# A change to a kernel

A Trainium2 kernel in Tile. Each change is traced through the code before it is run; then its result is given, and at the end why.

## The inputs

From the reference program:

~~~python
D_MODEL = 1024
BATCH = 1
SEQ = 1024
DEPTH = 1
DEC_BATCH = 8
DEC_SEQ = 8
PAST_LEN = 8192
PAGE_SIZE = 128
MIX_WIDTH = D_MODEL
A_GROUPS = 4
A_WIDTH = MIX_WIDTH // 2
A_CH = A_WIDTH // A_GROUPS
CHUNK = 128
R_HEADS = 4
R_WIDTH = MIX_WIDTH - A_WIDTH
R_DK = R_WIDTH // R_HEADS
R_DV = R_WIDTH // R_HEADS
RET_CHUNK = 128
ROPE_BASE = 10000.0
IN_WIDTH = 2 * A_WIDTH + 4 * R_WIDTH
N_MEM = 256
CA_HEADS = 4
CA_DH = D_MODEL // CA_HEADS
PEER_HEADS = 8
PEER_KEYS = 128
PEER_EXPERTS = PEER_KEYS * PEER_KEYS
PEER_TOPK = 16
PEER_DKEY = 256
PEER_DHALF = PEER_DKEY // 2
PEER_BLOCK = 128
ALPHA = (2 * DEPTH) ** 0.25
BETA = (8 * DEPTH) ** -0.25
LN_EPS = 1e-5
kernel_name = 'hybrid_gmlp_retention_peer_step'
_first_inputs = setup_inputs
_narrow_inputs = setup_inputs
~~~

The reference program's inputs, by name, type and shape:

~~~text
x_prompt: float32 [1, 1024, 1024]
x_sample: float32 [8, 8, 1024]
mem_prompt: float32 [1, 256, 1024]
cache_mem_k: float32 [1, 8, 256, 4, 256]
cache_mem_v: float32 [1, 8, 256, 4, 256]
state_ret: float32 [1, 8, 4, 128, 128]
w_in: float32 [1, 1024, 3072]
w_s: float32 [1, 4, 128, 128]
b_s: float32 [1, 4, 128]
gate_ln_g: float32 [1, 4, 128]
gate_ln_b: float32 [1, 4, 128]
ret_gn_g: float32 [1, 4, 128]
ret_gn_b: float32 [1, 4, 128]
w_o: float32 [1, 1024, 1024]
ln1_g: float32 [1, 1024]
ln1_b: float32 [1, 1024]
ca_wq: float32 [1, 1024, 1024]
ca_wk: float32 [1, 1024, 1024]
ca_wv: float32 [1, 1024, 1024]
ca_wo: float32 [1, 1024, 1024]
ln2_g: float32 [1, 1024]
ln2_b: float32 [1, 1024]
peer_wq: float32 [1, 1024, 2048]
peer_subkeys: float32 [1, 8, 2, 128, 128]
peer_u: float32 [1, 16384, 1024]
peer_v: float32 [1, 16384, 1024]
ln3_g: float32 [1, 1024]
ln3_b: float32 [1, 1024]
~~~

## The kernel

This version passes the check below. Parts that the changes do not touch are left out, as marked.

~~~python
from contextlib import ExitStack
import numpy as np
import concourse.bass as bass
import concourse.tile as tile
from concourse import mybir
from concourse._compat import with_exitstack
F32 = mybir.dt.float32
F32R = mybir.dt.float32r
I32 = mybir.dt.int32
U32 = mybir.dt.uint32
AF = mybir.ActivationFunctionType
ALU = mybir.AluOpType
AX = mybir.AxisListType
D = 1024
# ... lines 15 to 30 stand in the diff
NEG = -3.0e38
def rows(t):
    return 64 if t == SMP else 128
C_OFF = {}
def _consts():
    f = np.float32
    i = np.arange(128, dtype=np.float64)
# ... lines 38 to 66 left out
    put("bm", (bb[:, None] == np.arange(8)[None]) * 1.0)
    put("iota", np.tile(np.arange(128.0)[None], (128, 1)))
    put("i16", np.tile(np.arange(16.0)[None], (128, 1)))
    return np.concatenate(cols, 1)
CONST = _consts()
# ... lines 72 to 98 stand in the diff
    pg = ctx.enter_context(tc.tile_pool(name="pg", bufs=1))
    pc = ctx.enter_context(tc.tile_pool(name="pc", bufs=1, space=bass.MemoryType.PSUM))
    dr = ctx.enter_context(tc.tile_pool(name="dr", bufs=1, space=bass.MemoryType.DRAM))
    fctx = ExitStack()
    sb = fctx.enter_context(tc.tile_pool(name="sb", bufs=1))
    ps = fctx.enter_context(tc.tile_pool(name="ps", bufs=1, space=bass.MemoryType.PSUM))
    def T(shape, tag, bufs=1, dt=F32):
        return sb.tile(shape, dt, name=tag, tag=tag, bufs=bufs)
    def TG(shape, tag, bufs=1, dt=F32):
        return pg.tile(shape, dt, name=tag, tag=tag, bufs=bufs)
    def MM():
        return ps.tile([128, 512], F32, name="mm", tag="mm", bufs=3)
    def SM():
        return ps.tile([128, 512], F32, name="sm", tag="sm", bufs=3)
    def bc(ap1d, n, P=128):
        return bass.AP(tensor=ap1d.tensor, offset=ap1d.offset, ap=[[0, P], [1, n]])
    cst = TG([128, CONST.shape[1]], "cst")
    nc.scalar.dma_start(cst, a["const"])
    def C(name, P=128):
        o, n = C_OFF[name]
        return cst[:P, o:o + n]
# ... lines 120 to 127 stand in the diff
    maskv_s = C("mask_s").rearrange("p (h i) -> p h i", h=4)
    seq = []
    plan = []
    for bi, batch in enumerate(BATCHES):
        for name, n in (("w_in", 6), ("wk", 2), ("wv", 2), ("w_o", 2), ("wq", 2), ("wo", 2), ("pq", 4)):
            if name in ("wk", "wv") and bi:
# ... lines 134 to 147 stand in the diff
    nc.vector.memset(mhalf, -0.5)
    def load_small():
        nc.scalar.dma_start(wsT, a["wsT"])
# ... lines 151 to 153 left out
        nc.vector.tensor_tensor(wsT, wsT, C("tri").unsqueeze(1).to_broadcast([128, 4, 128]), op=ALU.mult)
        nc.vector.tensor_tensor(wsS, wsS, C("tri_s", 64).unsqueeze(1).to_broadcast([64, 4, 64]), op=ALU.mult)
        nc.vector.memset(S, 0.0)
    done = {}
    st = {}
    def stats(src, P, n, tag):
# ... lines 160 to 163 left out
        mv = TG([128, 4], "mv_" + tag, 3)
# ... lines 165 to 170 left out
        nc.scalar.activation(out, src, AF.Identity, bias=mv[:P, 3:4], scale=mv[:P, 2:3])
    def transposes(src, P, n):
        p = SM()
        for j in range(n):
            nc.tensor.transpose(p[:, j * P:(j + 1) * P], src[:P, j * 128:(j + 1) * 128], ident[:P, :P])
        return p
    def post_gate(t, c, p, gl):
        P = rows(t)
        uv = T([128, 512], "g1", 3)
        nc.scalar.activation(uv[:P], p[:P], AF.Gelu_apprx_tanh)
        van = uv[:, 256:512]
        for j in range(2):
            g = 2 * c + j
            mv = stats(uv[:P, 256 + j * 128:384 + j * 128], P, 128, "g")
            norm(van[:P, j * 128:(j + 1) * 128], uv[:P, 256 + j * 128:384 + j * 128], mv, P)
        nc.vector.tensor_mul(van[:P], van[:P], gl[:P, 0, :])
        nc.vector.tensor_add(van[:P], van[:P], gl[:P, 1, :])
        if t == SMP:
            nc.scalar.dma_start(a["gv_out"][:, c * 256:(c + 1) * 256], van[:64])
        yield
        m = SM()
        w, b = (wsS, bsS) if t == SMP else (wsT, bsT)
        for j in range(2):
            g = 2 * c + j
            nc.tensor.matmul(m[:P, j * 128:(j + 1) * 128], lhsT=w[:, g, :], rhs=van[:P, j * 128:(j + 1) * 128],
                             start=True, stop=True)
        for j in range(2):
            g = 2 * c + j
            nc.vector.scalar_tensor_tensor(st["cat", t][:P, g * 128:(g + 1) * 128], m[:P, j * 128:(j + 1) * 128],
                                           b[:, g:g + 1], uv[:P, j * 128:(j + 1) * 128], op0=ALU.add, op1=ALU.mult)
        yield
    def post_ret(t, h, p, gl):
# ... lines 203 to 209 stand in the diff
        nc.scalar.activation(th[:P], p[:P, 384:512], AF.Tanh, scale=0.5)
        co, si = st["rot", t][:P, 0:64], st["rot", t][:P, 64:128]
        tm = T([128, 2, 2, 64], "rt", 1)
        for j, dst, sc in ((0, q, qdv[:P, kind, h:h + 1]), (1, k, 128.0 ** -0.5)):
            x1 = p[:P, j * 128:j * 128 + 64]
            x2 = p[:P, j * 128 + 64:j * 128 + 128]
# ... lines 216 to 218 left out
            stt(dst[:, 0:64], x1, sc, co, op0=ALU.mult, op1=ALU.mult)
            stt(dst[:, 64:128], x2, sc, co, op0=ALU.mult, op1=ALU.mult)
            nc.vector.tensor_sub(dst[:, 0:64], dst[:, 0:64], tm[:P, j, 0, :])
            nc.vector.tensor_add(dst[:, 64:128], dst[:, 64:128], tm[:P, j, 1, :])
        nc.vector.scalar_tensor_tensor(sg, th[:P], 1.0, p[:P, 384:512], op0=ALU.add, op1=ALU.mult)
        nc.scalar.activation(kd, k, AF.Copy, scale=kdv[:P, kind, h:h + 1])
        yield
# ... lines 226 to 243 stand in the diff
        im = T([128, 128], "im", 2)
        nc.vector.tensor_mul(im[:P, :P], ip[:P, :P], (maskv_s if smp else maskv)[:P, h, :])
        yield
        op = SM()
        nc.tensor.matmul(op[:P, :128], lhsT=im[:P, :P], rhs=v, start=True, stop=False)
        if smp:
            for b in range(8):
                nc.tensor.matmul(op[:P, :128], lhsT=dg[:, b * 64:b * 64 + 64], rhs=S8[:, b, :],
# ... lines 252 to 263 stand in the diff
            nc.tensor.matmul(kv[:, :128], lhsT=kd, rhs=v, start=True, stop=True)
            nc.vector.scalar_tensor_tensor(S[:, h, :], S[:, h, :], GAM[h] ** 128, kv[:, :128], op0=ALU.mult,
                                           op1=ALU.add)
            if t == NT - 1:
                nc.scalar.dma_start(a["rp_out"][h], S[:, h, :])
        mv = stats(op[:P, :128], P, 128, "r")
        on = T([128, 128], "on", 1)
        norm(on[:P], op[:P, :128], mv, P)
        nc.vector.tensor_mul(on[:P], on[:P], gl[:P, 0, :128])
        nc.vector.tensor_add(on[:P], on[:P], gl[:P, 1, :128])
# ... lines 274 to 287 stand in the diff
    def xslice(t):
        return a["xs"] if t == SMP else a["xp"][t * 128:(t + 1) * 128, :]
    def post_res(t, c, p, key, res, which):
# ... lines 291 to 297 stand in the diff
                st["pre", t] = st.pop((res, t))
        pre = st["pre", t]
        h = pre[:P, c * 512:(c + 1) * 512]
        nc.vector.scalar_tensor_tensor(h, h, ALPHA, p[:P], op0=ALU.mult, op1=ALU.add)
        if c == 0:
            yield
            return
        del st["pre", t]
# ... lines 306 to 313 stand in the diff
            done["x2", t] = x2
        else:
            st[key, t] = pre
# ... lines 317 to 323 stand in the diff
        for j, n in enumerate("gb"):
            nc.sync.dma_start(g[:, j, :], bc(a[f"ln{which}_{n}"], 1024))
        st["ln", which] = g
    def softmax(sc, P):
# ... lines 328 to 334 stand in the diff
        nc.vector.reciprocal(mx[:P, 2:4], mx[:P, 2:4])
        for j in range(2):
            nc.vector.tensor_scalar(p[:P, j * 256:(j + 1) * 256], p[:P, j * 256:(j + 1) * 256], mx[:P, 2 + j:3 + j], None,
                                    op0=ALU.mult)
# ... lines 339 to 354 stand in the diff
        tp = transposes(pr[:P], P, 4)
# ... lines 356 to 391 stand in the diff
                                     start=b == 0 and j == 0, stop=b == 7 and j == 1)
        pr = softmax(sc, 64)
        tp = transposes(pr[:64], 64, 4)
        pT = T([128, 4, 128], "g4", 2)
        nc.scalar.activation(pT[:, :, :64], tp[:, :256].rearrange("p (a b) -> p a b", a=4), AF.Copy)
        cp = SM()
# ... lines 398 to 404 stand in the diff
                                     start=b == 0 and mb == 0, stop=b == 7 and mb == 1)
# ... lines 406 to 412 stand in the diff
        dn = t in DT
        if c == 0:
            st["eid", t] = T([128, 2, 128], "eid", 2)
            if dn:
                done["gw", t] = T([128, 128], "gwd", 2)
            else:
                done["gw", t] = TG([128, 128], "gw", NFL)
                done["ix", t] = TG([128, 128], "ix", NFL, I32)
                done["ixT", t] = TG([128, 128], "ixT", NFL, I32)
        q = T([128, 512], "g1", 3)
# ... lines 423 to 436 stand in the diff
        si = T([128, 4, 16], "si", 2, U32)
        for j in range(4):
            x = s[:P, j * 128:(j + 1) * 128]
# ... lines 440 to 456 left out
        fi = T([128, 2, 16], "fi", 2, U32)
        for j in range(2):
            x = cd[:P, j]
            nc.vector.max(fv[:P, j, 0:8], x)
            nc.vector.max_index(fi[:P, j, 0:8], fv[:P, j, 0:8], x)
            nc.vector.match_replace(x, fv[:P, j, 0:8], x, NEG)
            nc.vector.max(fv[:P, j, 8:16], x)
            nc.vector.max_index(fi[:P, j, 8:16], fv[:P, j, 8:16], x)
        yield
        ab = T([128, 2, 2, 16], "ab", 2, U32)
        nc.vector.tensor_scalar(ab[:P, 0], fi[:P], 4, None, op0=ALU.logical_shift_right)
        nc.vector.tensor_scalar(ab[:P, 1], fi[:P], 15, None, op0=ALU.bitwise_and)
        abf = T([128, 2, 2, 16], "abf", 2)
        nc.vector.tensor_copy(abf[:P], ab[:P])
# ... lines 471 to 477 stand in the diff
            for j in range(2):
                nc.vector.tensor_tensor(oh[:P, j], oh[:P, j], siv[:, w, j, :].unsqueeze(1).to_broadcast([P, 16, 16]),
                                        op=ALU.mult)
            nc.vector.tensor_reduce(ij[:P, w], oh[:P], axis=AX.X, op=ALU.add)
        eid = st["eid", t]
        if dn:
            nc.vector.tensor_copy(eid[:, :, c * 32:(c + 1) * 32].rearrange("p c (h e) -> p c h e", h=2), ij)
# ... lines 485 to 487 left out
            nc.vector.tensor_copy(done["ix", t][:P, c * 32:(c + 1) * 32], eid[:P, 0, c * 32:(c + 1) * 32])
# ... lines 489 to 495 left out
        for j in range(2):
            nc.vector.tensor_scalar(gw[:P, c * 32 + j * 16:c * 32 + j * 16 + 16],
                                    gw[:P, c * 32 + j * 16:c * 32 + j * 16 + 16], sm[:P, 2 + j:3 + j], None, op0=ALU.mult)
        done["u", t, c] = True
        yield
        if c == 3 and dn:
# ... lines 502 to 531 stand in the diff
            nc.tensor.transpose(tp[:, :P], eid[:P, 0, :], ident[:P, :P])
            nc.vector.tensor_copy(done["ixT", t][:, :P], tp[:, :P])
            done["v", t] = True
        yield
    active = []
    def add(t, g):
        active.append((t, g))
        step_all()
    def step_all():
        for e in list(active):
            try:
                next(e[1])
            except StopIteration:
                active.remove(e)
    def drain(t):
        while any(e[0] == t for e in active):
            step_all()
    def post_mem(which, c, mb, p):
        mk = T([128, 512], "g1", 3)
# ... lines 551 to 629 stand in the diff
    fin = [0]
    jobs = []
    vj = []
    for t in GT + [None]:
        uj = [("u", t, k) for k in range(128)] if t is not None else []
# ... lines 635 to 639 left out
    def finish(y, t, lg, lb):
        P = rows(t)
        mv = stats(y[:P], P, 1024, "y")
# ... lines 643 to 646 left out
    def dense():
        ctx2 = ctx.enter_context(ExitStack())
        pd = ctx2.enter_context(tc.tile_pool(name="pd", bufs=1))
        pp = ctx2.enter_context(tc.tile_pool(name="pp", bufs=1, space=bass.MemoryType.PSUM))
        def TD(shape, tag, bufs=1, dt=F32):
            return pd.tile(shape, dt, name=tag, tag=tag, bufs=bufs)
        def split(hi, lo, raw):
            nc.scalar.activation(hi, raw, AF.Copy)
# ... lines 655 to 703 stand in the diff
        def do_h(i):
            h, l = Uw.pop(i)
            p = pp.tile([128, nd * 128], F32, name="h", tag="h", bufs=2)
            for k in range(8):
                for j, (w, x) in enumerate(((h, xh), (h, xl), (l, xh))):
                    nc.tensor.matmul(p, lhsT=w[:, k, :], rhs=x[:, k, :], start=k == 0 and j == 0, stop=k == 7 and j == 2)
                if k % 2 and k < 7:
# ... lines 711 to 724 stand in the diff
            split_v(i)
            yield 1.35
        for f in range(NB // FB):
            for i in range((f + 1) * FB, (f + 2) * FB):
                if i < NB:
                    yield from do_h(i)
                    split_u(i + 2)
                    yield 1.35
            for n, t in enumerate(DT):
# ... lines 734 to 743 left out
                for j in range(2):
                    y = acc[n][:, j * 512:(j + 1) * 512]
# ... lines 746 to 752 stand in the diff
                if n == nd - 1:
                    for b in range(FB):
                        del A[f * FB + b], Vw[f * FB + b]
                        split_v((f + 1) * FB + b)
                yield 1.4
    def main():
        yield from front()
        fctx.close()
        yield from dense()
    def gathers():
        Z = TG([128, 8, 64], "Z")
        nc.vector.memset(Z, 0.0)
        bufs = {}
# ... lines 766 to 769 left out
        fl = {}
        def use(m):
# ... lines 772 to 782 left out
            else:
                c, r = i // 32, i % 32
                if i == 0:
                    tp = pc.tile([128, 512], F32, name="cb", tag="cb", bufs=2)
                    nc.tensor.transpose(tp[:, :P], hd[t][:P], ident[:P, :P])
                    wT[t] = TG([128, 128], "wT", 1)
                    nc.vector.tensor_copy(wT[t][:, :P], tp[:, :P])
                    comb[t] = [pc.tile([128, 512], F32, name="cb", tag="cb", bufs=2) for _ in range(2)]
                z = (r % 2) * 4
                if c == 0:
                    nc.vector.tensor_copy(Z[:, z:z + P // 32, 31], wT[t][:, :P].rearrange("p (c r) -> p r c", r=32)[:, r, :])
                for n in range(2):
# ... lines 795 to 801 stand in the diff
                    y = fl.pop(t)
                    lg, lb = TG([128, 1024], "gbuf", NG), TG([128, 1024], "gbuf", NG)
                    nc.sync.dma_start(lg, bc(a["ln3_g"], 1024))
                    nc.sync.dma_start(lb, bc(a["ln3_b"], 1024))
                    for n in range(2):
                        nc.vector.scalar_tensor_tensor(y[:P, n * 512:(n + 1) * 512], y[:P, n * 512:(n + 1) * 512], ALPHA,
                                                       comb[t][n][:P], op0=ALU.mult, op1=ALU.add)
# ... lines 809 to 832 left out
    while gens:
# ... lines 834 to 836 left out
        except StopIteration:
            del gens[n]
            continue
        if d is None:
            clocks[n] = max([clocks[o] for o in gens if o != n]) + 1e-3
# ... lines 842 to 849 stand in the diff
    from concourse.bass_utils import run_bass_kernel_spmd as _run
    x = {k: np.asarray(v) for k, v in inp.items()}
    w_in = x["w_in"][0]
    A = np.arange(1024).reshape(2, 4, 128)
    R = np.arange(1024, 3072).reshape(4, 4, 128)
    cols = np.concatenate([np.concatenate([A[0, 2 * c], A[0, 2 * c + 1], A[1, 2 * c], A[1, 2 * c + 1]]) for c in range(2)]
                          + [R[:, h].reshape(-1) for h in range(4)])
    ins = {
# ... lines 858 to 869 left out
        "wsS": np.tile(x["w_s"][0][:, :8, :8], (1, 8, 8)).transpose(2, 0, 1),
        "bsT": x["b_s"][0].T,
        "bsS": np.tile(x["b_s"][0][:, :8], (1, 8)).T,
# ... lines 873 to 899 left out
~~~

## The check

Each version is built for the chip and then run in the instruction-level simulator with its race detector on. The run must end, and the outputs must be finite and agree with the reference within bounds. A version can fail by a data race, a semaphore race, a deadlock, NaN or inf, wrong values, a read of memory that it has not written, or a refusal by the build. The simulator fills memory that was never written with NaN and refuses most reads of bytes that still belong to an earlier tile. Tile gives a tile its slot at its first write; tiles of one tag take their slots in the order in which the code first writes them, while other ready work may be reordered; a deadlock over slots is found when the kernel is built. The race detector takes semaphore waits and drains, with what follows from them, as order. Queue order serves between TensorE's matmuls and transposes, except in the row-tile case below; on another engine it does not order a compute instruction's write after an earlier compute instruction's read, whatever the distance. It also counts as data races, when nothing orders them, two engines on one PSUM bank and 32-partition quadrant, reads included; two matmuls from different row tiles of one tiling mode into one bank and quadrant; and two Pool instructions in which different Q7 cores both read or both write the same 16 partitions, the cores being counted from each operand's start partition. A wait on an engine's compute instruction covers its earlier compute instructions. Most reads of SBUF or PSUM bytes last written under another tensor's name are refused, padding included.

## Change 1, to the kernel above

~~~diff
--- before.py
+++ after.py
@@ -15,16 +15,21 @@
 NT = 8
 SMP = 8
 KB = 8
-QK = 1
+GK = 4
 ALPHA = 2.0 ** 0.25
 EPS = 1e-5
 GAM = [1.0 - 2.0 ** (-5.0 - h) for h in range(4)]
-BATCHES = [[0], [1, 2], [3, 8], [4, 5], [6, 7]]
-NWB = 8
-NG = 10
-LAG = 7
-NFL = 5
-GT = [0, 1, 2, 3, 8]
+BATCHES = [[0, 1], [2, 4, 8], [5, 6], [7, 3]]
+NW = 6
+NR = 3
+NAT = 4
+NA = 9
+NG = 8
+WP = (1, 2)
+LAG = 6
+NFL = 4
+ND = 2
+GT = [0, 1, 2, 8, 3]
 DT = [4, 5, 6, 7]
 FB = 2
 COST_G = 2.2
@@ -72,27 +77,47 @@
 class Weights:
     def __init__(self, nc, pool, seq, src):
         self.nc, self.pool, self.seq, self.src = nc, pool, seq, src
+        self.raw = {}
         self.tiles = {}
         self.loaded = 0
+        self.split = 0
         self.done = 0
         self.load()
     def load(self):
-        while self.loaded < len(self.seq) and self.loaded < self.done + NWB:
-            name, c, q = self.seq[self.loaded]
-            w = self.pool.tile([128, QK, 512], F32, name="w", tag="w", bufs=NWB)
-            self.nc.sync.dma_start(w, self.src[name][c, q])
-            self.tiles[self.loaded] = w
-            self.loaded += 1
-    def mm(self, i, p, lT, last):
-        for k in range(KB):
-            u = (KB // QK) * i + k // QK
-            self.nc.tensor.matmul(p, lhsT=lT(k), rhs=self.tiles[u][:, k % QK, :], start=k == 0, stop=k == KB - 1)
-            if last and k % QK == QK - 1:
+        nc = self.nc
+        while True:
+            if self.loaded < len(self.seq) and self.loaded < self.split + NR:
+                name, c, k = self.seq[self.loaded]
+                w = self.pool.tile([128, 512], F32, name="wr", tag="wr", bufs=NR)
+                nc.sync.dma_start(w, self.src[name][c, k])
+                self.raw[self.loaded] = w
+                self.loaded += 1
+            elif self.split < self.loaded and self.split < self.done + NW:
+                u = self.split
+                h = self.pool.tile([128, 512], F32R, name="wh", tag="wh", bufs=NW)
+                l = self.pool.tile([128, 512], F32R, name="wl", tag="wl", bufs=NW)
+                w = self.raw.pop(u)
+                nc.scalar.activation(h, w, AF.Copy)
+                eng = nc.gpsimd if u % WP[1] < WP[0] else nc.vector
+                eng.tensor_tensor(l, w, h.bitcast(F32), op=ALU.subtract)
+                del w
+                self.tiles[u] = (h, l)
+                self.split += 1
+            else:
+                return
+    def mm(self, i, grp, p, lT, last):
+        for k in range(grp * GK, (grp + 1) * GK):
+            u = KB * i + k
+            h, l = self.tiles[u]
+            for j, (x, w) in enumerate(((0, h), (0, l), (1, h))):
+                self.nc.tensor.matmul(p, lhsT=lT(x, k), rhs=w, start=k == 0 and j == 0, stop=k == KB - 1 and j == 2)
+            del h, l, w
+            if last:
                 del self.tiles[u]
                 self.done += 1
                 self.load()
             if k % 2:
-                yield 2.2
+                yield 1.3
 @with_exitstack
 def body(ctx: ExitStack, tc: tile.TileContext, a):
     nc = tc.nc
@@ -120,8 +145,10 @@
     ident = C("ident")
     i16 = C("i16")
     iota = C("iota")
-    gsc = dr.tile([16, 128, 128, 32], F32, name="gsc")
-    x2Td = {t: dr.tile([128, 8, 128], F32, name=f"x2T{t}") for t in DT}
+    gsc = dr.tile([32, 128, 128, 16], F32, name="gsc")
+    x2Td = {t: dr.tile([2, 128, 8, 128], F32, name=f"x2T{t}") for t in DT}
+    mkd = [dr.tile([128, 4, 256], F32, name=f"mkd{c}") for c in range(2)]
+    mvd = [dr.tile([2, 128, 512], F32, name=f"mvd{c}") for c in range(2)]
     qdv = C("qd").rearrange("p (t h) -> p t h", t=2)
     kdv = C("kd").rearrange("p (t h) -> p t h", t=2)
     maskv = C("mask").rearrange("p (h i) -> p h i", h=4)
@@ -134,14 +161,12 @@
                 continue
             for c in range(n):
                 plan.append((bi, name, c))
-                for q in range(KB // QK):
-                    seq.append((name, c, q))
+                for k in range(KB):
+                    seq.append((name, c, k))
     wsT = T([128, 4, 128], "wsT")
     wsS = T([64, 4, 64], "wsS")
     bsT = T([128, 4], "bsT")
     bsS = T([64, 4], "bsS")
-    memkT = T([128, 8, 256], "memkT")
-    memv = T([128, 2, 1024], "memv")
     S = T([128, 4, 128], "S")
     diag = None
     mhalf = TG([128, 1], "mhalf")
@@ -203,7 +228,7 @@
         P = rows(t)
         smp = t == SMP
         kind = int(smp)
-        r = T([128, 5, 128], "ret", 3)
+        r = T([128, 5, 128], "ret", 2)
         q, k, v, sg, kd = (r[:P, j, :] for j in range(5))
         nc.scalar.activation(v, p[:P, 256:384], AF.Copy)
         th = T([128, 128], "th", 1)
@@ -226,18 +251,16 @@
         tp = SM()
         nc.tensor.transpose(tp[:, 0:P], q, ident[:P, :P])
         nc.tensor.transpose(tp[:, 128:128 + P], k, ident[:P, :P])
-        qk = T([128, 2, 128], "g2", 3)
+        qk = T([128, 2, 128], "g2", 2)
         nc.scalar.activation(qk[:, :, :P], tp[:, :256].rearrange("p (a b) -> p a b", a=2)[:, :, :P], AF.Copy)
         if smp:
-            big = T([128, 4096], "big")
-            S8, vm, sn = (big[:, j * 1024:(j + 1) * 1024].rearrange("p (b e) -> p b e", b=8) for j in range(3))
-            dg = big[:, 3072:3648]
+            big = T([128, 2048], "big")
+            S8 = big[:, :1024].rearrange("p (b e) -> p b e", b=8)
+            dg = big[:, 1024:1600]
             nc.vector.memset(dg, 0.0)
             nc.sync.dma_start(S8, a["state"].rearrange("(b h) p e -> h p b e", h=4)[h])
             nc.vector.tensor_copy(dg.rearrange("p (b x) -> p b x", x=72)[:, :, 0:8],
                                   tp[:, :64].rearrange("p (b x) -> p b x", x=8))
-            nc.vector.tensor_tensor(vm[:64], v.unsqueeze(1).to_broadcast([64, 8, 128]),
-                                    C("bm", 64).unsqueeze(2).to_broadcast([64, 8, 128]), op=ALU.mult)
         yield
         ip = SM()
         nc.tensor.matmul(ip[:P, :P], lhsT=qk[:, 1, :P], rhs=qk[:, 0, :P], start=True, stop=True)
@@ -252,12 +275,15 @@
                                  start=False, stop=b == 7)
             for j in range(2):
                 kv = SM()
-                nc.tensor.matmul(kv, lhsT=kd, rhs=vm[:64, 4 * j:4 * j + 4, :].rearrange("p a b -> p (a b)"),
+                vm = T([128, 4, 128], "wr", NR)
+                nc.vector.tensor_tensor(vm[:64], v.unsqueeze(1).to_broadcast([64, 4, 128]),
+                                        C("bm", 64)[:, 4 * j:4 * j + 4].unsqueeze(2).to_broadcast([64, 4, 128]), op=ALU.mult)
+                nc.tensor.matmul(kv, lhsT=kd, rhs=vm[:64].rearrange("p a b -> p (a b)"),
                                  start=True, stop=True)
-                nc.vector.scalar_tensor_tensor(sn[:, 4 * j:4 * j + 4, :].rearrange("p a b -> p (a b)"),
+                nc.vector.scalar_tensor_tensor(S8[:, 4 * j:4 * j + 4, :].rearrange("p a b -> p (a b)"),
                                                S8[:, 4 * j:4 * j + 4, :].rearrange("p a b -> p (a b)"), GAM[h] ** 8, kv,
                                                op0=ALU.mult, op1=ALU.add)
-            nc.scalar.dma_start(a["rs_out"].rearrange("(b h) p e -> h p b e", h=4)[h], sn)
+            nc.scalar.dma_start(a["rs_out"].rearrange("(b h) p e -> h p b e", h=4)[h], S8)
         else:
             nc.tensor.matmul(op[:P, :128], lhsT=qk[:, 0, :], rhs=S[:, h, :], start=False, stop=True)
             kv = SM()
@@ -274,14 +300,28 @@
         nc.vector.scalar_tensor_tensor(st["cat", t][:P, 512 + h * 128:640 + h * 128], sg, 0.5, on[:P], op0=ALU.mult,
                                        op1=ALU.mult)
         yield
+    def aT_tile(t):
+        if t == SMP:
+            x = T([128, 2, 8, 64], "aT", NA, F32R)
+            return [x[:, :, 0:4, :], x[:, :, 4:8, :]]
+        return [T([128, 2, 4, 128], "aT", NA, F32R), None]
+    def aT_half(t, key, j):
+        x = st[key, t]
+        if x[j] is None:
+            x[j] = T([128, 2, 4, 128], "aT", NA, F32R)
+        return x[j]
+    def split_to(x, src):
+        nc.scalar.activation(x[:, 0], src, AF.Copy)
+        nc.vector.tensor_tensor(x[:, 1], src, x[:, 0].bitcast(F32), op=ALU.subtract)
+    def lhs(key, t):
+        x = st[key, t]
+        return lambda w, k: x[k // 4][:, w, k % 4, :]
     def to_aT(src, t, key):
         P = rows(t)
-        aT = T([128, 8, 128], "aT", 3)
-        st[key, t] = aT
+        st[key, t] = aT_tile(t)
         for j in range(2):
             p = transposes(src[:, j * 512:(j + 1) * 512], P, 4)
-            dst = aT[:, 4 * j:4 * j + 4, :P]
-            nc.scalar.activation(dst, p[:, :4 * P].rearrange("p (a b) -> p a b", a=4), AF.Copy)
+            split_to(aT_half(t, key, j), p[:, :4 * P].rearrange("p (a b) -> p a b", a=4))
     def post_cat(t):
         to_aT(st.pop(("cat", t)), t, "catT")
         yield
@@ -291,7 +331,7 @@
         P = rows(t)
         if c == 0:
             if res is None:
-                x = T([128, 1024], "nat", 3)
+                x = T([128, 1024], "nat", NAT)
                 nc.sync.dma_start(x[:P], xslice(t))
                 st["pre", t] = x
             else:
@@ -306,8 +346,10 @@
         mv = stats(pre[:P], P, 1024, "l")
         norm(pre[:P], pre[:P], mv, P)
         g = st["ln", which]
-        nc.vector.tensor_mul(pre[:P], pre[:P], g[:P, 0, :])
-        nc.vector.tensor_add(pre[:P], pre[:P], g[:P, 1, :])
+        for j, eng in ((0, nc.vector), (1, nc.gpsimd)):
+            h = pre[:P, j * 512:(j + 1) * 512]
+            eng.tensor_mul(h, h, g[:P, 0, j * 512:(j + 1) * 512])
+            eng.tensor_add(h, h, g[:P, 1, j * 512:(j + 1) * 512])
         if key == "x2":
             x2 = dr.tile([P, 1024], F32, name=f"x2d{t}")
             nc.sync.dma_start(x2, pre[:P])
@@ -317,7 +359,9 @@
         yield
         to_aT(pre[:P], t, key + "T")
         if key == "x2" and t in DT:
-            nc.sync.dma_start(x2Td[t], st["x2T", t])
+            for j in range(2):
+                for w in range(2):
+                    nc.sync.dma_start(x2Td[t][w, :, 4 * j:4 * j + 4, :], st["x2T", t][j][:, w].bitcast(F32))
         yield
     def load_ln(which):
         g = T([128, 2, 1024], "lng", 1)
@@ -328,7 +372,7 @@
         mx = T([128, 4], "mx", 2)
         nc.vector.tensor_reduce(mx[:P, 0:2], sc[:P].rearrange("p (h m) -> p h m", h=2), axis=AX.X, op=ALU.max,
                                 negate=True)
-        p = T([128, 512], "g3", 3)
+        p = T([128, 512], "g3", 2)
         for j in range(2):
             nc.scalar.activation(p[:P, j * 256:(j + 1) * 256], sc[:P, j * 256:(j + 1) * 256], AF.Exp,
                                  bias=mx[:P, j:j + 1], accum_out=mx[:P, 2 + j:3 + j])
@@ -339,16 +383,17 @@
         return p
     def post_att(t, c, p):
         P = rows(t)
+        mk, mv = st["mem"]
         qc = T([128, 512], "g1", 3)
         nc.scalar.activation(qc[:P], p[:P], AF.Copy, scale=1.0 / 16.0)
         yield
         tp = transposes(qc[:P], P, 4)
-        qT = T([128, 4, 128], "g2", 3)
+        qT = T([128, 4, 128], "g2", 2)
         nc.scalar.activation(qT, tp.rearrange("p (a b) -> p a b", a=4), AF.Copy)
         yield
         sc = SM()
         for j in range(4):
-            nc.tensor.matmul(sc[:, (j // 2) * 256:(j // 2 + 1) * 256], lhsT=qT[:, j, :], rhs=memkT[:, 4 * c + j, :],
+            nc.tensor.matmul(sc[:, (j // 2) * 256:(j // 2 + 1) * 256], lhsT=qT[:, j, :], rhs=mk[:, j, :],
                              start=j % 2 == 0, stop=j % 2 == 1)
         pr = softmax(sc, P)
         yield
@@ -356,36 +401,34 @@
         pT = T([128, 4, 128], "g4", 2)
         nc.scalar.activation(pT, tp.rearrange("p (a b) -> p a b", a=4), AF.Copy)
         if c == 0:
-            st["caT", t] = T([128, 8, 128], "aT", 3)
+            st["caT", t] = aT_tile(t)
         yield
         cp = SM()
         for d in range(4):
             for mb in range(2):
                 nc.tensor.matmul(cp[:, d * 128:(d + 1) * 128],
-                                 lhsT=memv[:, mb, c * 512 + d * 128:c * 512 + (d + 1) * 128],
+                                 lhsT=mv[:, mb, d * 128:(d + 1) * 128],
                                  rhs=pT[:, (d // 2) * 2 + mb, :], start=mb == 0, stop=mb == 1)
-        nc.scalar.activation(st["caT", t][:, 4 * c:4 * c + 4, :P], cp[:, :4 * P].rearrange("p (a b) -> p a b", a=4),
-                             AF.Copy)
+        split_to(aT_half(t, "caT", c), cp[:, :4 * P].rearrange("p (a b) -> p a b", a=4))
         yield
     def post_att_s(c, p):
         t = SMP
-        big = T([128, 4096], "big")
-        ring = [big[:, j * 512:(j + 1) * 512].rearrange("p (a b) -> p a b", a=2) for j in range(5)]
-        dg = big[:, 2560:3712].rearrange("p (d x) -> p d x", d=2)
+        big = T([128, 2048], "big")
+        dg = big[:, :1152].rearrange("p (d x) -> p d x", d=2)
         nc.vector.memset(dg, 0.0)
         dgv = dg.rearrange("p d (b x) -> p d b x", x=72)[:, :, :, 0:8]
         qc = T([128, 512], "g1", 3)
         nc.scalar.activation(qc[:64], p[:64], AF.Copy, scale=1.0 / 16.0)
         if c == 0:
-            st["caT", t] = T([128, 8, 128], "aT", 3)
+            st["caT", t] = aT_tile(t)
         tp = transposes(qc[:64], 64, 4)
-        qT = T([128, 4, 128], "g2", 3)
+        qT = T([128, 4, 128], "g2", 2)
         nc.scalar.activation(qT[:, :, :64], tp[:, :256].rearrange("p (a b) -> p a b", a=4), AF.Copy)
         sc = SM()
         for h in range(2):
             nc.vector.tensor_copy(dgv, qT[:, 2 * h:2 * h + 2, :64].rearrange("p d (b x) -> p d b x", x=8))
             for b in range(8):
-                kb = ring[(8 * h + b) % 5]
+                kb = T([128, 2, 256], "wr", NR)
                 nc.sync.dma_start(kb, a["ckT"][b, 2 * c + h])
                 for j in range(2):
                     nc.tensor.matmul(sc[:64, h * 256:(h + 1) * 256], lhsT=dg[:, j, b * 64:b * 64 + 64], rhs=kb[:, j, :],
@@ -398,7 +441,7 @@
         for h in range(2):
             nc.vector.tensor_copy(dgv, pT[:, 2 * h:2 * h + 2, :64].rearrange("p d (b x) -> p d b x", x=8))
             for b in range(8):
-                vb = ring[(16 + 8 * h + b) % 5]
+                vb = T([128, 2, 256], "wr", NR)
                 nc.sync.dma_start(vb, a["cv"][b].rearrange("(mb p) d -> p mb d", p=128)[:, :, c * 512 + h * 256:c * 512 + h * 256 + 256])
                 for mb in range(2):
                     nc.tensor.matmul(cp[:64, h * 256:(h + 1) * 256], lhsT=dg[:, mb, b * 64:b * 64 + 64], rhs=vb[:, mb, :],
@@ -406,7 +449,7 @@
         ca = T([128, 512], "g1", 3)
         nc.scalar.activation(ca[:64], cp[:64], AF.Copy)
         cp = transposes(ca[:64], 64, 4)
-        nc.scalar.activation(st["caT", t][:, 4 * c:4 * c + 4, :64], cp[:, :256].rearrange("p (a b) -> p a b", a=4), AF.Copy)
+        split_to(aT_half(t, "caT", c), cp[:, :256].rearrange("p (a b) -> p a b", a=4))
         yield
     def post_peer(t, c, p, sub):
         P = rows(t)
@@ -423,14 +466,14 @@
         nc.scalar.activation(q[:P], p[:P], AF.Copy)
         yield
         tp = transposes(q[:P], P, 4)
-        qT = T([128, 4, 128], "g2", 3)
+        qT = T([128, 4, 128], "g2", 2)
         nc.scalar.activation(qT[:, :, :P], tp[:, :4 * P].rearrange("p (a b) -> p a b", a=4), AF.Copy)
         yield
         sp = SM()
         for j in range(4):
             nc.tensor.matmul(sp[:P, j * 128:(j + 1) * 128], lhsT=qT[:, j, :P], rhs=sub[:, j, :], start=True,
                              stop=True)
-        s = T([128, 512], "g3", 3)
+        s = T([128, 512], "g3", 2)
         nc.scalar.activation(s[:P], sp[:P], AF.Copy)
         yield
         sv = T([128, 4, 16], "sv", 2)
@@ -471,7 +514,7 @@
         ij = T([128, 2, 2, 16], "ij", 2)
         siv = sif[:P].rearrange("p (h c) e -> p c h e", c=2)
         for w in range(2):
-            oh = T([128, 2, 16, 16], "oh", 1)
+            oh = T([128, 2, 16, 16], "g4", 2)
             nc.vector.tensor_tensor(oh[:P].rearrange("p h e x -> p (h e) x"),
                                     abf[:P, w].rearrange("p h e -> p (h e)").unsqueeze(2).to_broadcast([P, 32, 16]),
                                     i16[:P].unsqueeze(1).to_broadcast([P, 32, 16]), op=ALU.is_equal)
@@ -502,30 +545,32 @@
             tp = SM()
             for j, src in enumerate((eid[:, 0, :], eid[:, 1, :], gw)):
                 nc.tensor.transpose(tp[:, j * 128:(j + 1) * 128], src, ident)
-            kt = T([128, 3, 128], "kt", 2)
+            kt = T([128, 3, 128], "kt", 1)
             nc.scalar.activation(kt, tp[:, :384].rearrange("p (a b) -> p a b", a=3), AF.Copy)
             yield
             n = DT.index(t)
             while st.get("gsl"):
                 yield
             st["gsl"] = True
-            for q in range(4):
-                gs = T([128, 128, 32], "big")
-                for tt in range(0, 32, 4):
+            for q in range(8):
+                gs = T([128, 128, 16], "big")
+                for tt in range(0, 16, 4):
                     g4 = SM()
+                    tk = q * 16 + tt
+                    oj = T([128, 4, 128], "oj", 1)
+                    nc.vector.tensor_tensor(oj, iota.unsqueeze(1).to_broadcast([128, 4, 128]),
+                                            kt[:, 1, tk:tk + 4].unsqueeze(2).to_broadcast([128, 4, 128]), op=ALU.is_equal)
                     for r in range(4):
-                        tok = q * 32 + tt + r
-                        oh = T([128, 2, 128], "ohd", 2)
-                        nc.vector.tensor_scalar(oh[:, 0, :], iota, kt[:, 1, tok:tok + 1], None, op0=ALU.is_equal)
-                        nc.vector.tensor_scalar(oh[:, 1, :], iota, kt[:, 0, tok:tok + 1], kt[:, 2, tok:tok + 1],
+                        oi = T([128, 128], "oi", 3)
+                        nc.vector.tensor_scalar(oi, iota, kt[:, 0, tk + r:tk + r + 1], kt[:, 2, tk + r:tk + r + 1],
                                                 op0=ALU.is_equal, op1=ALU.mult)
-                        nc.tensor.matmul(g4[:, r * 128:(r + 1) * 128], lhsT=oh[:, 0, :], rhs=oh[:, 1, :], start=True,
+                        nc.tensor.matmul(g4[:, r * 128:(r + 1) * 128], lhsT=oj[:, r, :], rhs=oi, start=True,
                                          stop=True)
                     nc.scalar.activation(gs[:, :, tt:tt + 4].rearrange("p i t -> p t i"),
                                          g4.rearrange("p (t i) -> p t i", t=4), AF.Copy)
                     if tt % 8 == 4:
                         yield
-                nc.sync.dma_start(gsc[4 * n + q], gs)
+                nc.sync.dma_start(gsc[8 * n + q], gs)
             st["gsl"] = False
         elif c == 3:
             tp = SM()
@@ -551,79 +596,107 @@
         nc.scalar.activation(mk, p, AF.Copy)
         nc.scalar.dma_start(a["mk_out" if which == "wk" else "mv_out"][mb * 128:(mb + 1) * 128, c * 512:(c + 1) * 512], mk)
         if which == "wv":
-            nc.vector.tensor_copy(memv[:, mb, c * 512:(c + 1) * 512], mk)
+            nc.scalar.dma_start(mvd[c][mb], mk)
             yield
             return
         yield
         tp = transposes(mk, 128, 4)
-        nc.vector.tensor_copy(memkT[:, 4 * c:4 * c + 4, mb * 128:(mb + 1) * 128], tp.rearrange("p (a b) -> p a b", a=4))
-        yield
+        mt = T([128, 4, 128], "g2", 2)
+        nc.vector.tensor_copy(mt, tp.rearrange("p (a b) -> p a b", a=4))
+        nc.scalar.dma_start(mkd[c][:, :, mb * 128:(mb + 1) * 128], mt)
+        yield
+    def load_mem(c):
+        mk = T([128, 4, 256], "memk")
+        nc.sync.dma_start(mk, mkd[c])
+        mv = T([128, 2, 512], "memv")
+        nc.sync.dma_start(mv, mvd[c].rearrange("m p d -> p m d"))
+        st["mem"] = (mk, mv)
+    def load_split(t, key, srcs):
+        st[key, t] = aT_tile(t)
+        n = 64 if t == SMP else 128
+        r = T([128, 1024], "nat", NAT)
+        nc.sync.dma_start(r[:, :8 * n].rearrange("p (k t) -> p k t", k=8), srcs)
+        for j in range(2):
+            split_to(aT_half(t, key, j), r[:, 4 * j * n:4 * (j + 1) * n].rearrange("p (k t) -> p k t", k=4))
     W = Weights(nc, sb, seq, a)
+    KEY = {"w_in": "xT", "w_o": "catT", "wq": "x1T", "wo": "caT", "pq": "x2T", "wk": "memT", "wv": "memT"}
+    NCH = {"w_in": 6, "w_o": 2, "wq": 2, "wo": 2, "pq": 4, "wk": 2, "wv": 2}
     def front():
-        memT = T([128, 2, 8, 128], "big")
         for i, (bi, name, c) in enumerate(plan):
             batch = BATCHES[bi]
+            key = KEY[name]
             if name == "w_in" and c == 0:
-                while fin[0] + NFL < sum(1 for x in GT if x <= batch[-1]):
+                while fin[0] + NFL < sum(1 for b in BATCHES[:bi + 1] for x in b if x in GT):
                     yield None
                 for t in batch:
-                    P = rows(t)
-                    aT = T([128, 8, 128], "aT", 3)
-                    nc.sync.dma_start(aT[:, :, :P], a["xsT"] if t == SMP else a["xpT"][t])
-                    st["xT", t] = aT
-                    st["cat", t] = T([128, 1024], "nat", 3)
+                    load_split(t, "xT", a["xsT"] if t == SMP else a["xpT"][t])
                     st["rot", t] = T([128, 128], "rot", 3)
                     nc.scalar.dma_start(st["rot", t], a["rot"][t])
                 if bi == 0:
                     load_small()
-                    nc.sync.dma_start(memT, a["memT"].rearrange("m p k t -> p m k t"))
             if name == "w_in":
-                gl = T([128, 2, 256], "gl", 3)
+                gl = T([128, 2, 256], "gl", 2)
                 for j, n in enumerate("gb"):
                     if c < 2:
                         nc.sync.dma_start(gl[:, j, :], bc(a["gate_ln_" + n][c * 256:(c + 1) * 256], 256))
                     else:
                         nc.sync.dma_start(gl[:, j, :128], bc(a["ret_gn_" + n][(c - 2) * 128:(c - 1) * 128], 128))
             if name == "pq":
-                sub = T([128, 4, 128], "sub", 2)
+                sub = T([128, 4, 128], "sub", 1)
                 nc.sync.dma_start(sub, a["subT"][:, 4 * c:4 * c + 4, :])
             if name == "w_o" and c == 0:
                 load_ln(1)
             if name == "wo" and c == 0:
                 load_ln(2)
+            tiles = batch
             if name in ("wk", "wv"):
-                for mb in range(2):
-                    p = MM()
-                    yield from W.mm(i, p, lambda k: memT[:, mb, k, :], mb == 1)
-                    add("m", post_mem(name, c, mb, p))
-                    yield 1.0
-                continue
+                tiles = [0, 1]
+                if name == "wk" and c == 0:
+                    for t in tiles:
+                        load_split(t, "memT", a["memT"][t])
             if name == "wq" and c == 0:
                 drain("m")
-            for t in batch:
-                P = rows(t)
-                if c == 0:
-                    if name == "w_o":
-                        drain(t)
-                        add(t, post_cat(t))
-                    drain(t)
-                key = {"w_in": "xT", "w_o": "catT", "wq": "x1T", "wo": "caT", "pq": "x2T"}[name]
-                lT = st[key, t]
-                p = MM()
-                yield from W.mm(i, p[:P], lambda k: lT[:, k, :P], t == batch[-1])
-                if c == {"w_in": 5, "w_o": 1, "wq": 1, "wo": 1, "pq": 3}[name]:
-                    del st[key, t]
-                if name == "w_in":
-                    add(t, post_gate(t, c, p, gl) if c < 2 else post_ret(t, c - 2, p, gl))
-                elif name == "w_o":
-                    add(t, post_res(t, c, p, "x1", None, 1))
-                elif name == "wq":
-                    add(t, post_att_s(c, p) if t == SMP else post_att(t, c, p))
-                elif name == "wo":
-                    add(t, post_res(t, c, p, "x2", "x1", 2))
-                else:
-                    add(t, post_peer(t, c, p, sub))
-                yield 1.5
+                load_mem(0)
+            ps = {}
+            for grp in range(KB // GK):
+                for t in tiles:
+                    P = 128 if key == "memT" else rows(t)
+                    if grp == 0:
+                        if c == 0 and key not in ("xT", "memT"):
+                            if name == "w_o":
+                                drain(t)
+                                add(t, post_cat(t))
+                            drain(t)
+                        if name == "w_in" and c == 0:
+                            st["cat", t] = T([128, 1024], "nat", NAT)
+                        ps[t] = MM()
+                    p = ps[t]
+                    lt = t == tiles[-1]
+                    yield from W.mm(i, grp, p[:P], lhs(key, t), lt)
+                    if grp < KB // GK - 1:
+                        step_all()
+                        continue
+                    del ps[t]
+                    if c == NCH[name] - 1 and name != "wk":
+                        del st[key, t]
+                    if name == "w_in":
+                        add(t, post_gate(t, c, p, gl) if c < 2 else post_ret(t, c - 2, p, gl))
+                    elif name == "w_o":
+                        add(t, post_res(t, c, p, "x1", None, 1))
+                    elif name == "wq":
+                        if c == 1 and t == tiles[0]:
+                            for x in tiles:
+                                drain(x)
+                            load_mem(1)
+                        add(t, post_att_s(c, p) if t == SMP else post_att(t, c, p))
+                    elif name == "wo":
+                        add(t, post_res(t, c, p, "x2", "x1", 2))
+                    elif key == "memT":
+                        add("m", post_mem(name, c, t, p))
+                    else:
+                        add(t, post_peer(t, c, p, sub))
+                    del p
+                    yield 0.5
         while active:
             step_all()
             yield 3.0
@@ -655,49 +728,46 @@
             nc.vector.tensor_tensor(lo, raw, hi.bitcast(F32), op=ALU.subtract)
         nd = len(DT)
         NB = 128
-        xh = TD([128, 8, nd * 128], "xh", 1, F32R)
-        xl = TD([128, 8, nd * 128], "xl", 1, F32R)
+        xf = [TD([128, 8, nd * 128], f"x{w}", 1) for w in range(2)]
+        xh, xl = (x.bitcast(F32R) for x in xf)
         raw, Uw, Vw, Gb = {}, {}, {}, {}
-        NR = 2
         def load_u(i):
             if i < NB:
-                raw["u", i] = TD([128, 8, 128], "ur", NR)
+                raw["u", i] = TD([128, 8, 128], "ur", ND)
                 nc.sync.dma_start(raw["u", i], a["Ud"][i])
         def load_v(i):
             if i < NB:
-                raw["v", i] = TD([128, 1024], "vr", NR)
+                raw["v", i] = TD([128, 1024], "vr", ND)
                 nc.sync.dma_start(raw["v", i], a["V"][i * 128:(i + 1) * 128, :])
         def load_g(q):
-            if q < NB // 4:
-                Gb[q] = TD([128, 16, 4, 32], "G", 2)
-                nc.sync.dma_start(Gb[q].rearrange("p g i t -> p g (i t)"),
-                                  gsc[:, :, 4 * q:4 * q + 4, :].rearrange("g p i t -> p g (i t)"))
+            if q < NB // 8:
+                for h in range(2):
+                    Gb[q, h] = TD([128, 16, 8, 16], "G", 3)
+                    nc.sync.dma_start(Gb[q, h].rearrange("p g i t -> p g (i t)"),
+                                      gsc[16 * h:16 * h + 16, :, 8 * q:8 * q + 8, :].rearrange("g p i t -> p g (i t)"))
         def split_u(i):
             if i < NB:
                 h, l = TD([128, 8, 128], "uh", 2, F32R), TD([128, 8, 128], "ul", 2, F32R)
                 split(h, l, raw.pop(("u", i)))
                 Uw[i] = (h, l)
-                load_u(i + NR)
+                load_u(i + ND)
         def split_v(i):
             if i < NB:
                 h, l = TD([128, 1024], "vh", FB + 1, F32R), TD([128, 1024], "vl", FB + 1, F32R)
                 split(h, l, raw.pop(("v", i)))
                 Vw[i] = (h, l)
-                load_v(i + NR)
+                load_v(i + ND)
         acc = []
         for n, t in enumerate(DT):
-            r = TD([128, 1024], "vr", NR)
-            r3 = r.rearrange("p (k t) -> p k t", k=8)
-            nc.sync.dma_start(r3, x2Td[t])
-            split(xh[:, :, n * 128:(n + 1) * 128], xl[:, :, n * 128:(n + 1) * 128], r3)
+            for w in range(2):
+                nc.sync.dma_start(xf[w][:, :, n * 128:(n + 1) * 128], x2Td[t][w])
             y = TD([128, 1024], "acc", nd)
             nc.sync.dma_start(y, done["x2", t])
             acc.append(y)
-        for i in range(NR):
+        for i in range(ND):
             load_u(i)
             load_v(i)
         load_g(0)
-        load_g(1)
         split_u(0)
         split_u(1)
         A = {}
@@ -711,14 +781,15 @@
                     yield 1.35
             ga = TD([128, nd * 128], "ga", 2)
             nc.scalar.activation(ga, p, AF.Gelu_apprx_tanh)
-            nc.vector.tensor_tensor(ga.rearrange("p (g t) -> p g t", t=32), ga.rearrange("p (g t) -> p g t", t=32),
-                                    Gb[i // 4][:, :, i % 4, :], op=ALU.mult)
+            gv = ga.rearrange("p (h g t) -> p h g t", h=2, t=16)
+            for j in range(2):
+                nc.vector.tensor_tensor(gv[:, j], gv[:, j], Gb[i // 8, j][:, :, i % 8, :], op=ALU.mult)
             ah, al = TD([128, nd * 128], "ah", 2 * FB, F32R), TD([128, nd * 128], "al", 2 * FB, F32R)
             split(ah, al, ga)
             A[i] = (ah, al)
-            if i % 4 == 3:
-                del Gb[i // 4]
-                load_g(i // 4 + 2)
+            if i % 8 == 7:
+                del Gb[i // 8, 0], Gb[i // 8, 1]
+                load_g(i // 8 + 1)
         for i in range(FB):
             yield from do_h(i)
             split_u(i + 2)
@@ -746,7 +817,7 @@
                     nc.vector.scalar_tensor_tensor(y, y, ALPHA if f == 0 else 1.0, o[j], op0=ALU.mult, op1=ALU.add)
                 if f == NB // FB - 1:
                     if n == 0:
-                        lg, lb = TD([128, 1024], "vr", NR), TD([128, 1024], "vr", NR)
+                        lg, lb = TD([128, 1024], "vr", ND), TD([128, 1024], "vr", ND)
                         nc.sync.dma_start(lg, bc(a["ln3_g"], 1024))
                         nc.sync.dma_start(lb, bc(a["ln3_b"], 1024))
                     finish(acc[n], t, lg, lb)
@@ -795,7 +866,7 @@
                     nc.tensor.matmul(comb[t][n][32 * c:32 * c + 32, :], lhsT=Z[:, z + c, 31 - r:63 - r], rhs=g[:, n * 512:(n + 1) * 512],
                                      start=r == 0, stop=r == 31, tile_position=(0, 32 * c))
                 if i == P - 16:
-                    fl[t] = TG([128, 1024], "fy")
+                    fl[t] = TG([128, 1024], "gbuf", NG)
                     nc.sync.dma_start(fl[t][:P], done["x2", t])
                 if i == P - 1:
                     fin[0] += 1
@@ -842,8 +913,7 @@
         else:
             clocks[n] += d
 def _w(w, n):
-    w = w.reshape(KB // QK, QK, 128, n, 512)
-    return np.ascontiguousarray(w.transpose(3, 0, 2, 1, 4))
+    return np.ascontiguousarray(w.reshape(KB, 128, n, 512).transpose(2, 0, 1, 3))
 def kernel(**inp):
     import concourse.bacc as _bacc
     import concourse.tile as _tile
~~~

### Trace

1. The diff, hunk by hunk.
- Constants: QK/NWB go; GK=4, NW=6, NR=3, NAT=4, NA=9, NG=8. BATCHES becomes [[0,1],[2,4,8],[5,6],[7,3]], with GT reordered.
- Weights: raw ring `wr` (3 slots), split pairs `wh`/`wl` (6 slots each, F32R), three matmuls per k.
- DRAM: gsc is reshaped; x2Td gets a hi/lo axis; mkd and mvd are new.
- post_ret: `ret` 3→2, `g2` 3→2, `big` halved; `vm` moves to tag `wr`; S8 is updated in place.
- aT tiles: F32R halves, tag `aT`, 9 slots; `to_aT` goes through `split_to`.
- post_res: LN multiply/add is divided between VectorE and GpSimd. x2T is stored as hi/lo.
- post_att/post_att_s: memk/memv are reloaded per c; kb and vb move to tag `wr`.
- post_peer: `oh` moves to `g4`; `oj`/`oi` are new; 8 gsc writes of 16 tokens.
- front: grp loop, `ps`, load_mem, load_split.
- dense: x planes loaded by DMA, G ring of 3 with halves. gathers: `fl` on `gbuf`. `_w` is reshaped.

2. `_w`: `reshape(KB,128,n,512).transpose(2,0,1,3)` gives [n][k][128][512]. `self.src[name][c, k]` reads [128,512]. The shapes agree.

3. Weight ring state. `load` loads while `loaded < split + NR` and splits while `split < done + NW`. At the start: load 0..2, then the loop alternates until split=6 and loaded=9. Whenever `load` returns before the end of seq, split=done+6 and loaded=done+9. So the three newest `wr` tiles, raws done+6, done+7 and done+8, hold all three slots, and their readers (the ACT copy and the subtract) are not yet written in code.

4. Raw done+6 is freed by its split, which writes a `wh` tile. The six `wh` slots hold done..done+5. So unit done+6 needs unit done to be released, meaning every tile of the batch has run its matmuls with unit done. Any other user of tag `wr` therefore waits for future weight matmuls. Can such a user sit ahead of something those matmuls need?

5. First `wr` guest, a middle head: post_ret(8,h) in batch [2,4,8]. Its steps are: (1) reads p; (2) transposes, dg; (3) ip, im; (4) op, `vm`, kv, norm. Step 1 runs at add in grp 1. Steps 2, 3 and 4 run at the `step_all()` calls after tiles 2, 4 and 8 of grp 0 in the next chunk. At step 4, done=base+4, so `vm` needs unit base+4 consumed by the matmuls of grp 1. Those matmuls use already open `ps` banks and xT halves, which need nothing from `sm`. They can be scheduled ahead, so heads 0 to 2 proceed.

6. Last head, h=3 (c=5). The next plan entry is w_o c=0, since wk/wv are skipped for bi=1. After c=5, done=base, the index of w_o c=0 k=0. Raws base+6..base+8 occupy `wr`. For t=2 the code runs `drain(t)`, `add(t, post_cat(t))`, `drain(t)`. At entry gen 2 has run step 3, gen 4 step 2 and gen 8 step 1.
- drain(2), pass 1: gen 2 step 4, gen 4 step 3, gen 8 step 2.
- pass 2: gen 2 ends, gen 4 step 4, gen 8 step 3.
- add post_cat(2): gen 4 ends, gen 8 runs step 4, then post_cat(2) runs its transposes.

No W.mm of w_o has been written yet.

7. In gen 8 step 4, `kv = SM()` is followed by `vm = T([128, 4, 128], "wr", NR)` and the matmul that first writes kv with `rhs=vm[:64]...`. Vm's first write needs the slot of raw base+6. By step 4 that waits for `wh` unit base, hence for the w_o c=0 k=0 matmuls of tiles 2, 4 and 8.

8. What do those matmuls read? `lhs(key, t)` with key `catT`: x[0][:, w, 0, :], filled by `split_to` from `p = transposes(...)`, and `transposes` opens with `p = SM()`. Tag `sm` has 3 slots and its tiles are first written in code order. The post_cat transposes come after kv in that order. So they wait for kv's first write, which waits for vm.

9. Does the exact step schedule matter? For tile 8 it does not: `drain(8)` finishes gen 8 before post_cat(8) is added, so kv always precedes the catT(8) transposes, and unit base cannot be released without tile 8's matmul. Does half-granularity help? catT half 0 comes from cat columns 0:512, the gate part, so its data does not need the retention result; the `sm` order still puts its PSUM tile behind kv. The cycle stays: vm → raw base+6 split → wh unit base → w_o matmul of tile 8 → catT(8) → its sm tile → kv → vm.

10. Could a `wr` slot be free after all? Only if seq were near its end; w_o of batch 1 has wq, wo, pq and two more batches behind it. Batch 0 holds no SMP tile, so this is the first time it arises.

11. post_att_s compared. kb at c=0 waits for wq c=1 grp 0 matmuls, which read x1T, ready already. At c=1 it waits for wo c=0 k=0..2, which read caT half 0, produced at c=0; each read is a 64-element block that does not overlap the half 1 writes at 256..511 and 768..1023. `mm` slots are freed by `qc`, written before kb. No cycle there.

12. Remaining places. `ret` with 2 slots: r(8,h) waits for gen 2 to end, whose later steps do not need p of tile 8. GpSimd operands are `w`, `h`, `l` and `pre`, all SBUF, which suits an engine without PSUM access. S8 in place: the op matmuls read it before the update in program order, with tile dependencies between them. Dense x planes: two 128-partition DMAs per tile fill every column of `xf[w]` before use. G: 2 live halves plus one of the next pair fit 3 slots; the second half waits only for group q's last reads, which are earlier in code. mkd/mvd: `drain("m")` precedes load_mem, so the writers are traced first. An SBUF total cannot be formed from the printed lines.

13. Weighing: the suspicion on `vm` in tag `wr` follows through to a closed cycle on every schedule that honours tag order. It would be met while the kernel is built, before any simulated race or value could show. No other place gave a fault. The forecast is a slot deadlock at batch [2,4,8], on entering w_o.

Verdict before the run: it deadlocks (chance of passing: 5 in 100).

### Result

The version deadlocked.

~~~text
DeadlockException: Deadlock detected!
Tile memk_6519 (needed by I-6520, InstDMACopy from kernel.py::610) is waiting for a slot of tag 'memk' (without tag= or offset=, a tile's tag is its name) of pool 'sb' (bufs=1); all of that tag's slots are held by memk_5990.
Tile memv_6521 (needed by I-6522, InstDMACopy from kernel.py::612) is waiting for a slot of tag 'memv' (without tag= or offset=, a tile's tag is its name) of pool 'sb' (bufs=1); all of that tag's slots are held by memv_5992.
Tile lng_6786 (needed by I-6787, InstDMACopy from kernel.py::369) is waiting for a slot of tag 'lng' (without tag= or offset=, a tile's tag is its name) of pool 'sb' (bufs=1); all of that tag's slots are held by lng_5445.
Tile sub_7470 (needed by I-7471, InstDMACopy from kernel.py::646) is waiting for a slot of tag 'sub' (without tag= or offset=, a tile's tag is its name) of pool 'sb' (bufs=1); all of that tag's slots are held by sub_7253.
Tile nat_5701 (needed by I-5702, InstDMACopy from kernel.py::335) is waiting for a slot of tag 'nat' (without tag= or offset=, a tile's tag is its name) of pool 'sb' (bufs=4); all of that tag's slots are held by nat_3545, nat_3618, nat_3681, nat_5681.
Tile wh_5626 (needed by I-5628, InstActivation from kernel.py::100) is waiting for a slot of tag 'wh' (without tag= or offset=, a tile's tag is its name) of pool 'sb' (bufs=6); all of that tag's slots are held by wh_5241, wh_5250, wh_5379, wh_5388, wh_5397, wh_5406.
Tile wr_5512 (needed by I-5513, InstTensorTensor from kernel.py::279) is waiting for a slot of tag 'wr' (without tag= or offset=, a tile's tag is its name) of pool 'sb' (bufs=3); all of that tag's slots are held by wr_5392, wr_5401, wr_5410.
Tile big_6198 (needed by I-6199, InstMemset from kernel.py::418) is waiting for a slot of tag 'big' (without tag= or offset=, a tile's tag is its name) of pool 'sb' (bufs=1); all of that tag's slots are held by big_5475.
[cut]
~~~

## Trying a fix

Step 9 found the cycle: wr_5512 is `vm`, its slots held by wr_5392, wr_5401, wr_5410; wh_5626 is the blocked split. The same slip, three tiles over a two-slot ring held until later code, stands at `eid`: eid(8) waits while `ij` copies pile up. The message is cut.

~~~diff
--- before.py
+++ after.py
@@ -276,5 +276,5 @@
             for j in range(2):
                 kv = SM()
-                vm = T([128, 4, 128], "wr", NR)
+                vm = T([128, 4, 128], "g4", 2)
                 nc.vector.tensor_tensor(vm[:64], v.unsqueeze(1).to_broadcast([64, 4, 128]),
                                         C("bm", 64)[:, 4 * j:4 * j + 4].unsqueeze(2).to_broadcast([64, 4, 128]), op=ALU.mult)
@@ -456,5 +456,5 @@
         dn = t in DT
         if c == 0:
-            st["eid", t] = T([128, 2, 128], "eid", 2)
+            st["eid", t] = T([128, 2, 128], "nat", NAT) if t == SMP else T([128, 2, 128], "eid", 2)
             if dn:
                 done["gw", t] = T([128, 128], "gwd", 2)
~~~

During w_in, `g4` is used only by `cd` and `oh`, each released within its step, so `vm` no longer waits for weights. In pq the `nat` tiles are drained; tile 8's `eid` takes one of four and leaves three for batch [5,6]. Otherwise eid(8) would need eid(2), held until c=3, while ij(8,0) and ij(8,1) fill both `ij` slots. Neither tag grows, so space is unchanged. Unrun later batches and the fuller `gbuf` ring remain the risk. Chance of passing: 66 in 100.

The patched version gave wrong values.

~~~text
output 0 (1, 1024, 1024): relative error 7.975e-02 (under 2e-2 is asked for); farthest at (0, 393, 965): 2.389828681945801 for 1.2903778553009033
output 1 (8, 8, 1024): relative error 5.055e-04 (under 2e-2 is asked for); farthest at (0, 1, 1000): -0.6375179290771484 for -0.6493638753890991
output 2 (1, 1, 256, 4, 256): relative error 4.325e-07 (under 2e-2 is asked for); farthest at (0, 0, 221, 2, 11): 2.4746501445770264 for 2.474653720855713
output 3 (1, 1, 256, 4, 256): relative error 4.305e-07 (under 2e-2 is asked for); farthest at (0, 0, 69, 2, 148): 1.5225752592086792 for 1.5225718021392822
output 4 (1, 1, 4, 128, 128): relative error 8.319e-02 (under 2e-2 is asked for); farthest at (0, 0, 3, 111, 93): -1.1700307130813599 for -0.6931897401809692
[cut]
~~~

### A second try, on top of the first

The first fault is gone: the version now builds and runs, and a wrong order it hid shows. Output 0 is farthest at row 393, which is tile 3 (384 to 511), and output 4 is `rp_out`. `S` is a recurrence: each prompt tile reads `S[:, h, :]` and then updates it, in the order of `BATCHES`. The change runs 0, 1, 2, 4, 5, 6, 7, 3, so tiles 4 to 7 lack tile 3, tile 3 reads a state with later tiles in it, and `rp_out` leaves at `t == NT - 1`, before tile 3's update. Tile 8 has its own state; output 1 stays at 5.055e-04. A repair must run 0 to 7 ascending. Sorting `BATCHES` alone would put a fifth gather tile in batch 1, so the roles move along.

~~~diff
--- before.py
+++ after.py
@@ -20,5 +20,5 @@
 EPS = 1e-5
 GAM = [1.0 - 2.0 ** (-5.0 - h) for h in range(4)]
-BATCHES = [[0, 1], [2, 4, 8], [5, 6], [7, 3]]
+BATCHES = [[0, 1], [2, 3, 8], [4, 5], [6, 7]]
 NW = 6
 NR = 3
@@ -30,6 +30,6 @@
 NFL = 4
 ND = 2
-GT = [0, 1, 2, 8, 3]
-DT = [4, 5, 6, 7]
+GT = [0, 1, 2, 8, 7]
+DT = [3, 4, 5, 6]
 FB = 2
 COST_G = 2.2
~~~

The patch renames tiles 4, 5, 6, 7, 3 to 3, 4, 5, 6, 7, so batch sizes, gather and dense roles, slot counts and the `NFL` wait match the version that just ran to its end. `S` now passes through tiles 0 to 7 in order and tile 7 writes the final state. Printed uses of `DT` go by membership, index, length or iteration. The risk is a left-out line that assumes dense tiles start at 4, or a fault in the cut outputs. Chance of passing: 91 in 100.

The patched version passed the check.

The last run confirms that the order of `BATCHES` was the remaining fault and that the version builds and agrees with the reference; it was not run on a chip. The patch cures the fault. It gives up tile 3 as the last gather tile, which becomes tile 7, and makes `vm` share `g4` with `cd`, `oh` and `pT`. No run tested the `eid` hunk alone, so its need is not proven. The gather and dense split and the `wr` and `wh` rings stay.

## Why change 1 failed

The deciding rule comes from the stated check: tiles of one tag are first written in code order, so a scratch tile in `wr` waits for the raws placed ahead of it. Before the change `vm` lay in `big`, freed by the previous head's own accesses, written earlier.

The runs showed a second fault. Tile keeps reads and updates of `S` in the order in which the code writes them, so the order of tiles in `BATCHES` is part of the result. No slot or race rule guards it. The original `BATCHES` took the prompt tiles in ascending order, with tile 8 beside them on its own state.

On a chip. The build stops while the instructions are being ordered, so no program exists and nothing reaches a chip.

The trace in hindsight. Steps 4 and 6 to 9 decided the deadlock: full `wr` and `wh` rings, the drain order that writes tile 8's `kv` before any `w_o` matmul of the batch, and the return path through `sm`. The waits on `memk`, `memv`, `lng`, `sub`, `nat_5701` and `big_6198` are for later tiles and need no second cause.

Step 11's finding that `kb` and `vb` in `wr` close no cycle is borne out: the patched version leaves them there, builds and passes. Step 12's claims on `ret`, `G` and the dense planes gave no fault either. Its list of GpSimd operands leaves out `g`, the `lng` tile, which lies in SBUF too.

Step 1 lists the new `BATCHES`, but no step follows `S` through it, so step 13's statement that no other place gave a fault missed the order of the prompt tiles. The trace also did not count the `eid` tiles of a batch of three against their two slots.

To carry over. When a scratch tile moves into a tag that a prefetching weight ring keeps full, find the instruction that frees its slot and check whether that instruction needs, through data or through another tag's first-write order, the scratch tile itself or anything that waits for it. A wait for an instruction written later is harmless where that instruction does not wait in turn, as for heads 0 to 2 in step 5. Test the last chunk of a phase, where the next weights multiply a result that is still being made. When a change reorders tiles, follow every state that is carried from tile to tile, and recount the rings for the largest batch.
